# A change to a kernel

A Trainium2 kernel in raw Bass. Each change is traced through the code before it is run; then its result is given, and at the end why.

## The inputs

From the reference program:

~~~python
D_MODEL = 1024
BATCH = 1
SEQ = 256
DEPTH = 1
MEM_LEN = 256
EPS = 1e-6
M_HEADS = 4
M_DV = D_MODEL // 8
M_DQK = M_DV // 2
M_CONV = 4
M_CHUNK = 64
A_HEADS = 8
A_KV_HEADS = 2
A_DH = 64
WINDOW = 128
A_BLOCK = 128
X_HEADS = 4
X_DH = D_MODEL // X_HEADS
P_HEADS = 8
P_NKEYS = 128
P_EXPERTS = P_NKEYS * P_NKEYS
P_KEY_DIM = 128
P_TOPK = 16
P_TOKEN_BLOCK = 128
IN_SIZES = (M_HEADS * M_DQK, M_HEADS * M_DQK, M_HEADS * M_DV, M_HEADS * M_DV, M_HEADS, M_HEADS,
            A_HEADS * A_DH, A_KV_HEADS * A_DH, A_KV_HEADS * A_DH)
P_IN = sum(IN_SIZES)
MIX_WIDTH = M_HEADS * M_DV + A_HEADS * A_DH
PLE_DIM = 256
GLA_HEADS = 4
GLA_DK = D_MODEL // 8
GLA_DV = D_MODEL // 4
GLA_GATE_RANK = 16
GLA_GATE_TAU = 16.0
GLA_CHUNK = 64
MOBA_HEADS = 8
MOBA_DH = D_MODEL // 8
MOBA_BLOCK = 256
MOBA_TOPK = 3
MOBA_QCHUNK = 32
D_FF = 4 * D_MODEL
N_IN = sum(IN_SPLITS)
_drawn_inputs = setup_inputs
def setup_inputs(seed=0):
    out = dict(first_inputs(seed))
    for name, value in second_inputs(seed + 1).items():
        if name != "x":
            out[name + "_2"] = value
    return out
def setup_inputs(seed=0):
    import zlib
    import numpy as np
    out = dict(_drawn_inputs(seed))
    spreads = {}
    factors = {'g_mix': 3.775,
     'conv_b': 5.956,
     'b_igate': 200.0,
     'g_mhead': 7.543,
     'sinks': 6.415,
     'g_cross': 8.0,
     'g_mem': 8.0,
     'g_ffn': 8.0,
     'w_pq': 3.794,
     'sub_keys1': 3.843,
     'sub_keys2': 3.874,
     'expert_down': 4.24,
     'expert_up': 3.765,
     'g_final': 2.697,
     'norm_mix_2': 3.126,
     'gla_gate_b_2': 7.831,
     'gla_out_norm_2': 7.355,
     'moba_q_norm_2': 8.0,
     'moba_k_norm_2': 8.0,
     'norm_ple_2': 200.0,
     'norm_mlp_2': 8.0,
     'p_2': 6.369,
     'w_ple_gate_2': 8.0,
     'w_ple_2': 6.352}
    for name, (base, spread) in spreads.items():
        noise = np.random.default_rng([zlib.crc32(name.encode()), seed]).standard_normal(out[name].shape)
        drawn = base * np.exp(spread * noise) if base else spread * noise
        out[name] = __import__('jax').numpy.asarray(drawn.astype(out[name].dtype))
    for name, factor in factors.items():
        out[name] = (out[name] * factor).astype(out[name].dtype)
    return out
~~~

## The kernel

This version passes the check below. Parts that the changes do not touch are left out, as marked.

~~~python
from contextlib import ExitStack
import numpy as np
import concourse.bass as bass
from concourse import mybir
F32 = mybir.dt.float32
F32R = mybir.dt.float32r
I32 = mybir.dt.int32
U32 = mybir.dt.uint32
ALU = mybir.AluOpType
ACT = mybir.ActivationFunctionType
AX = mybir.AxisListType.X
EPS = 1e-6
# ... lines 13 to 16 left out
TILES = [("akv", 1, "f"), ("qk", 1, "f"), ("aq", 1, "f"), ("mv", 1, "t"), ("mo", 1, "t"), ("wo1", 2, "t"), ("xq", 2, "f"),
         ("xk", 2, "f"), ("xv", 2, "t"), ("xo", 2, "t"), ("pq", 4, "f"), ("gq", 1, "f"), ("gk", 1, "f"), ("gv", 2, "t"),
# ... lines 19 to 22 left out
for _name, _c, _ in TILES:
    FIRST[_name] = _n
    _n += 1 if _name == "akv" else 2 * _c
LAYERS = [("akv", 0), ("qk", 0), ("aq", 0), ("mv", 0), ("mo", 0), ("xk", 0), ("xk", 1), ("xv", 0), ("wo1", 0),
          ("wo1", 1), ("xv", 1), ("xq", 0), ("xq", 1), ("xo", 0), ("xo", 1), ("pq", 0), ("pq", 1), ("pq", 2),
# ... lines 28 to 39 left out
KIND = {name: kind for name, _, kind in TILES}
# ... lines 41 to 43 left out
    def __init__(self, sem, keys, by=1):
        dict.__init__(self)
        self.sem = sem
# ... lines 47 to 49 left out
def program(nc, A, out):
    ctx = ExitStack()
    with ctx:
        def sb(name, shape, dt=F32):
            return ctx.enter_context(nc.sbuf_tensor(name, shape, dt))
        def count(name, keys, by=1):
            return Count(ctx.enter_context(nc.semaphore(name)), keys, by)
# ... lines 57 to 59 left out
        X = sb("X", [128, 2, 1024])
# ... lines 61 to 73 left out
        ident = sb("ident", [128, 128])
# ... lines 75 to 102 left out
        def col(n):
            used_cols[0] += n
            assert used_cols[0] <= 352
            return st[:, used_cols[0] - n:used_cols[0]]
# ... lines 107 to 139 left out
        XG = pair(Bf[0])
# ... lines 141 to 143 left out
        GF = Bf[2][:, 1024:2048]
# ... lines 145 to 156 left out
        HG = XG
        dump = Bf[2][:, 0:1024]
        HS = [dump, GF]
# ... lines 160 to 190 left out
        LAST_XO, FIRST_PQ = NUM["xo", 1, 1], NUM["pq", 0, 0]
# ... lines 192 to 205 left out
        LEFT = {FIRST_PQ + 7: ("low", NUM["xo", 0, 0]), FIRST_PQ + 1: ("low", NUM["xo", 0, 1]),
                FIRST_PQ + 2: ("low", NUM["xo", 1, 0]), FIRST_PQ + 6: ("used", NUM["xo", 0, 0])}
# ... lines 208 to 218 left out
        norm = {key: (col(2), col(2), col(2)) for key in ("x", "mem", "h1", "x3", "x4")}
        norm.update({("h2", tb): (col(1), col(1), col(1)) for tb in range(2)})
        norm["hm"] = (col(8), col(8), col(8))
        for j in range(4):
            norm["bn", j] = (col(8), col(8), col(8))
            norm["o", j] = (col(2), col(2), col(2))
        den = col(8)
        swm_, sws, swk = ([col(4) for _ in range(4)] for _ in range(3))
# ... lines 227 to 233 stand in the diff
                                            "mem", "gb2", "bqk", "gffn", "gfin", "ggn", "gw2", "pT", "wple")}
        ld = {}
        for i in range(RING):
            ld.update(count(f"ring{i}", RINGED[i::RING], 16))
        ld[NUM["ple", 0, 0]] = at["wple"]
# ... lines 239 to 257 left out
        NORMS = ["x", "mem", "hm", "h1", ("h2", 0), ("h2", 1), ("final", 0), ("final", 1), ("bn", 0)]
        NORMS += [("o", j) for j in range(4)] + [("bn", j) for j in range(1, 4)] + ["x3", "x4"]
        sqs = count("sqs", [n for n in NORMS if n[0] != "bn"])
# ... lines 261 to 265 left out
        const = count("const", ["ident", "all"])
# ... lines 267 to 328 left out
        RES = [("wo1", k, tb) for k in range(2) for tb in range(2)] + [("xo", k, tb) for tb in range(2) for k in range(2)]
        RES += [(n, k, tb) for n in ("wo2", "dn") for k in range(2) for tb in range(2)]
        res = count("res", RES)
# ... lines 332 to 334 left out
        xpt = count("xpt", range(4))
        xgs = count("xgs", range(2))
        qsum = count("qsum", [0])
        scu = count("scu", range(8))
        idx = count("idx", ["best", (0, 0, 0)] + HT)
# ... lines 340 to 347 stand in the diff
        ats = count("ats", [0])
        sas = count("sas", [(n, hp) for n in range(3) for hp in range(2)])
        grg = count("grg", [(k, tb) for k in range(2) for tb in range(2)])
        ons = count("ons", [(tb, hp) for tb in range(2) for hp in range(2)])
        qns = count("qns", [(j, tb) for j in range(4) for tb in range(2)])
# ... lines 353 to 362 left out
        GROUPS = []
# ... lines 364 to 395 left out
        layer_groups("wo1", 0, lambda tb: res["wo1", 0, tb])
        pair_groups("sT", 3, lambda i: swt[i])
        GROUPS += [(("sV", 2), lo_part["att", 2])]
        layer_groups("wo1", 1, lambda tb: res["wo1", 1, tb])
# ... lines 400 to 403 left out
        GROUPS += [{"q": (("xq", p // 2, p % 2), xqs[p // 2, p % 2]), "S": (("XS", p), xex[p]),
                    "T": (("XT", p), xpt[p]), "V": (("XV", p), lo_part["o", p])}[s] for s, p in CROSS]
        GROUPS += [(("xo", 0, 0), res["xo", 0, 0]), (("xo", 1, 0), res["xo", 1, 0])]
        GROUPS += [(("h2T", 0, 0), lo_part["h2", 0, 0]), (("xo", 0, 1), res["xo", 0, 1])]
        GROUPS += [(("h2T", 0, 1), lo_part["h2", 0, 1]), (("xo", 1, 1), res["xo", 1, 1])]
# ... lines 409 to 415 stand in the diff
        GROUPS += [(("ple", tb, h), pws[tb, h]) for tb in range(2) for h in range(2)]
        GROUPS += [(("x2T", 0, k), lo_part["x2", 0, k]) for k in range(2)]
        GROUPS += [(("gv", 0, 0), gvs[0, 0])] + [(("x2T", 1, k), lo_part["x2", 1, k]) for k in range(2)]
        GROUPS += [(("gv", 1, 0), gvs[1, 0])]
        GROUPS += [(("gv", 0, 1), gvs[0, 1]), ("lr", glrs[0]), (("gv", 1, 1), gvs[1, 1])]
# ... lines 421 to 458 left out
        GROUPS += [(("yT", j), lo_part["y", j]) for j in range(2)] + [(("wo2", 0, 0), res["wo2", 0, 0])]
        GROUPS += [(("yT", j), lo_part["y", j]) for j in range(2, 4)] + [(("wo2", 0, 1), res["wo2", 0, 1])]
        layer_groups("wo2", 1, lambda tb: res["wo2", 1, tb])
# ... lines 462 to 464 left out
        for k in range(2):
            layer_groups("dn", k, lambda tb, k=k: res["dn", k, tb])
# ... lines 467 to 470 left out
        FIXED = {("xo", 0, 0): 4, ("xo", 1, 0): 5, ("xo", 0, 1): 6, ("xo", 1, 1): 7}
        for tb in range(2):
# ... lines 473 to 476 left out
        for tb in range(2):
# ... lines 478 to 488 left out
        for tb in range(2):
# ... lines 490 to 492 left out
        for key, freed in GROUPS:
            if key in FIXED:
                b = FIXED[key]
            elif key[0] == "acc":
# ... lines 497 to 572 left out
        for s, p in CROSS:
            if s == "q":
                f_marks("xq", p // 2, p % 2)
            else:
                MARKS += [("X" + s, p)]
        MARKS += [("xo", 0, 0), ("xo", 1, 0), ("h2T", 0, 0), ("low", 25), ("h2T", 0, 1), ("low", 26), ("low", 27),
                  ("pq", 0, 0), ("sc", 0, 0), ("used", 25), ("xo", 0, 1), ("used", 27), ("xo", 1, 1), ("h2T", 1, 0),
                  ("h2T", 1, 1), ("pq", 0, 1)]
        n = NUM["xo", 0, 0]
        assert n == 25
        USED.update({n: ("used", n), n + 1: ("xo", 0, 1), n + 2: ("used", n + 2), n + 3: ("xo", 1, 1),
                     FIRST_PQ: ("pq", 0, 1)})
        for h in range(8):
            for tb in range(2):
                for n in range(8):
                    i = 32 * h + 16 * tb + 2 * n
                    MARKS += [("ex", i), ("ex", i + 1)]
# ... lines 590 to 664 left out
        def ps_of(key):
            return banks[BANK[key][0]]
        block = ctx.enter_context(nc.Block())
        @block.sync
        def _(e):
            for tb in range(2):
                e.dma_start(X[:, tb, :], A["x"][tb * 128:tb * 128 + 128, :]).then_inc(at[f"x{tb}"][0], 16)
            for n in ASKED_FOR:
                name, k, h = HALVES[n]
                if (name, k, h) == ("xv", 0, 0):
                    e.dma_start(PWB[:, :], A["wple"]).then_inc(at["wple"][0], 16)
                    e.dma_start(pT[:, :, :], A["pT"]).then_inc(at["pT"][0], 16)
# ... lines 677 to 688 left out
            for k, tb, o, n in LAST:
                c = slice(k * 512 + o, k * 512 + o + n)
# ... lines 691 to 694 left out
        def _(e):
            e.memset(ident[:, :], 0.0).then_inc(gstep.sem)
# ... lines 697 to 730 left out
            for i in range(256):
# ... lines 732 to 738 left out
                if i == 2:
                    e.wait_ge(*pe["xo", 1, 1])
                if i == 6:
                    e.wait_ge(*pe["pq", 0, 1])
                if i >= NG:
                    e.wait_ge(*pe["ex", i - NG])
# ... lines 745 to 747 left out
            e.wait_ge(*pe["ex", 255])
# ... lines 749 to 752 left out
        def _(e):
# ... lines 754 to 818 left out
            def flip_block(key, name, k, tb):
                ps = bank((key, tb, k))
                e.wait_ge(*res[name, k, tb])
# ... lines 822 to 834 left out
            def flip(key, j, name):
                ps = bank((key, j))
                for tb in range(2):
                    e.wait_ge(*res[name, j // 2, tb])
                    for kk in range(2):
                        o = kk * 256 + tb * 128
                        m = e.transpose(ps[:, o:o + 128], X[:, tb, (2 * j + kk) * 128:(2 * j + kk + 1) * 128], ident[:, :])
                mark(m, (key, j))
            e.wait_ge(*gstep[1])
            for _ in range(22):
                e.matmul(banks[7][:, 0:128], ones[:, :], ones[:, :], start=True, stop=True)
            for j in range(4):
                turn("xT", j, X, [diags[:, 0, :], diags[:, 1, :]], [dg["x", 0], dg["x", 1]])
# ... lines 848 to 866 left out
            for tb in range(2):
                m = e.transpose(ps[:, tb * 128:tb * 128 + 128], avf[:, tb * 128:tb * 128 + 128], ident[:, :])
# ... lines 869 to 873 left out
            for z in range(2):
                m = e.matmul(ps[0:4, z * 256:z * 256 + 256], ident[0:8, 4 * z:4 * z + 4], gfe, start=True, stop=True)
# ... lines 876 to 881 left out
            for tb in range(2):
                for z, src in enumerate((aa, mm_)):
                    m = e.transpose(ps[:, 8 * tb + 4 * z:8 * tb + 4 * z + 4], src[:, tb * 128:tb * 128 + 128],
                                    ident[0:4, 0:4])
            mark(m, "acT")
            for j in range(4):
                ps = bank(("mT", j))
                for tb in range(2):
                    e.wait_ge(*dg["mem", tb])
                    for kk in range(2):
                        o = kk * 256 + tb * 128
                        m = e.transpose(ps[:, o:o + 128], mem[:, tb, (2 * j + kk) * 128:(2 * j + kk + 1) * 128], ident[:, :])
# ... lines 894 to 930 left out
            def head_turns(j):
                for i in (2 * j, 2 * j + 1):
                    ps = bank(("sT", i))
                    e.wait_ge(*swn[i])
                    for c in range(3):
                        m = e.transpose(ps[:, c * 128:c * 128 + 128], swP[i % 4][:, c * 128:c * 128 + 128], ident[:, :])
# ... lines 937 to 952 left out
            for j in range(2):
# ... lines 954 to 957 left out
                if j == 0:
                    e.wait_ge(*hmn[0])
                    for c in range(2):
                        ps = bank(("hmT", c))
                        for cc in range(2):
                            for tb in range(2):
                                m = e.transpose(ps[:, cc * 256 + tb * 128:cc * 256 + tb * 128 + 128],
                                                hm[:, tb, (2 * c + cc) * 128:(2 * c + cc + 1) * 128], ident[:, :])
# ... lines 966 to 980 left out
            for s, p in CROSS:
# ... lines 982 to 992 left out
                if s == "T":
                    ps = bank(("XT", p))
                    e.wait_ge(*xnm[p])
                    for mb in range(2):
                        for tb in range(2):
                            m = e.transpose(ps[:, mb * 256 + tb * 128:mb * 256 + tb * 128 + 128],
                                            xP[p % 3][:, tb * 256 + mb * 128:tb * 256 + mb * 128 + 128], ident[:, :])
# ... lines 1000 to 1012 left out
            for k in range(2):
                t_block("xo", k, 0, 0, oT, ot if k == 0 else None)
                mark(t_block("xo", k, 1, 0, oT, ot if k == 0 else None), ("xo", k, 0))
            def output_terms(k, h, terms):
                n = NUM["xo", k, h]
                e.wait_ge(*lo[n])
                w = [p[:, :].rearrange("p (k n) -> p k n", k=4) for p in PARTS[n]]
                ps = bank(("xo", k, 1)) if (h, terms[0]) == (0, 1) else ps_of(("xo", k, 1))
# ... lines 1021 to 1025 left out
            flip_block("h2T", "xo", 0, 0)
            mark(output_terms(0, 0, [1]), ("low", 25))
            flip_block("h2T", "xo", 1, 0)
# ... lines 1029 to 1050 left out
            e.wait_ge(*at["sk"])
            scores_block(0)
            mark(output_terms(0, 0, [2]), ("used", 25))
            mark(output_terms(0, 1, [0, 2]), ("xo", 0, 1))
            mark(output_terms(1, 0, [0, 2]), ("used", 27))
            mark(output_terms(1, 1, [1, 0, 2]), ("xo", 1, 1))
            def keep_warm(n):
                for _ in range(n):
                    e.matmul(banks[4][:, 0:128], ones[:, :], ones[:, :], start=True, stop=True)
            keep_warm(4)
            for k in range(2):
                flip_block("h2T", "xo", k, 1)
# ... lines 1063 to 1069 left out
            acc = [[bank(("acc", tb, h)) for h in range(2)] for tb in range(2)]
# ... lines 1071 to 1096 left out
            def turn_block(tb, k):
                ps = bank(("x2T", tb, k))
                e.wait_ge(*dg["x2", tb, k])
                for kk in range(4):
                    m = e.transpose(ps[:, kk * 128:kk * 128 + 128], HS[tb][:, (4 * k + kk) * 128:(4 * k + kk + 1) * 128],
                                    ident[:, :])
                mark(m, ("x2T", tb, k))
            for h in range(8):
                for tb in range(2):
                    for n in range(8):
                        for i in (32 * h + 16 * tb + 2 * n, 32 * h + 16 * tb + 2 * n + 1):
                            s = 16 * h + i % 16
                            e.wait_ge(*dgx[i])
                            e.wait_ge(*gath[i])
                            for hf in range(2):
                                m = e.matmul(acc[tb][hf][:, :], diags[:, i % 4, :],
                                             rows[i % NG][:, 1024 + 512 * hf:1536 + 512 * hf], start=(s == 0),
                                             stop=(s == 127))
# ... lines 1115 to 1120 stand in the diff
                            scores(SCORED[h, tb, n])
                        if (h, tb, n) in FEATURES:
                            features(*FEATURES[h, tb, n])
                        if (h, tb, n) == (7, 1, 4):
                            for k in range(2):
# ... lines 1126 to 1144 left out
            for hp in range(2):
                ps = bank(("z", hp))
                if hp == 0:
                    e.wait_ge(*glrs[0])
                    e.wait_ge(*at["gw2"])
# ... lines 1150 to 1169 left out
            for tb in range(2):
# ... lines 1171 to 1173 left out
                for h in range(4):
                    m = e.transpose(ps[:, h * 128:h * 128 + 128],
                                    klT[:, h * 256 + tb * 128:h * 256 + tb * 128 + 128], ident[:, :])
# ... lines 1177 to 1199 left out
            def turn_heads(j):
                for tb in range(2):
                    e.wait_ge(*qns[j, tb])
                for hp in range(2):
                    ps = bank(("bT", j, hp))
                    for c in range(2):
                        for tb in range(2):
                            h = 2 * hp + c
                            m = e.transpose(ps[:, c * 256 + tb * 128:c * 256 + tb * 128 + 128],
                                            QN[:, tb, h * 128:h * 128 + 128], ident[:, :])
# ... lines 1210 to 1242 left out
            for j in range(4):
                ps = bank(("oT2", j))
                for tb in range(2):
                    e.wait_ge(*ons[tb, j // 2])
                    for kk in range(2):
                        o = kk * 256 + tb * 128
                        m = e.transpose(ps[:, o:o + 128], oN[:, tb, (2 * j + kk) * 128:(2 * j + kk + 1) * 128],
                                        ident[:, :])
# ... lines 1251 to 1257 left out
            for h in range(11):
# ... lines 1259 to 1265 left out
                if 2 <= h < 10:
# ... lines 1267 to 1269 left out
                    for j in range(3):
                        m = e.transpose(ps[:, j * 128:j * 128 + 128], moP[p % 3][:, j * 128:j * 128 + 128], ident[:, :])
# ... lines 1272 to 1285 left out
            def turn_branches(j):
                ps = bank(("yT", j))
                for tb in range(2):
                    e.wait_ge(*wbs[j // 2, tb])
                    for kk in range(2):
                        o = kk * 256 + tb * 128
                        m = e.transpose(ps[:, o:o + 128], yg[:, tb, (2 * j + kk) * 128:(2 * j + kk + 1) * 128], ident[:, :])
# ... lines 1293 to 1314 left out
            for k in range(8):
                hf, r = k // 4, k % 4
                if r == 0:
                    pss = [bank(("dn", hf, tb)) for tb in range(2)]
                for h in range(2):
# ... lines 1320 to 1325 left out
                    for tb in range(2):
                        need = {2 * h + j: ulo[2 * r + h, j] for j in range(2)} if hf + tb == 0 else None
# ... lines 1328 to 1330 left out
                        if r == 3 and h == 1:
                            mark(m, ("dn", hf, tb))
# ... lines 1333 to 1340 left out
            for h in range(2):
# ... lines 1342 to 1344 left out
                for i, (_, tb, o, c) in enumerate(LAST[2:]):
# ... lines 1346 to 1354 left out
        def _(e):
# ... lines 1356 to 1385 left out
            def fetch(name, dst, src):
                e.dma_start(dst, src).then_inc(at[name][0], 16)
# ... lines 1388 to 1394 left out
            def sqrt(key):
                e.wait_ge(*var[key])
                v, ss = fin[key[1]][1:3] if key[0] == "final" else norm[key][1::-1]
                e.activation(ss, v, ACT.Sqrt).then_inc(root.sem)
            def square(key, src, *waits):
                for w in waits:
                    e.wait_ge(*w)
                e.activation(junk[:, 0, :], src[:, 0, :], ACT.Square, accum_out=norm[key][0][:, 0:1]).then_inc(sqs.sem)
# ... lines 1403 to 1407 left out
            square("x", X, at["x0"])
            sqrt("x")
            split_to(0)
            e.wait_ge(*at["gains"])
# ... lines 1412 to 1429 left out
            e.wait_ge(*at["thin"])
# ... lines 1431 to 1456 left out
            square("mem", mem, at["mem"])
# ... lines 1458 to 1492 left out
            def head_exps(j):
                e.wait_ge(*swm[j])
                for a in range(2):
                    P = swP[(2 * j + a) % 4]
                    for tb, (c0, c1) in enumerate(((0, 128), (128, 384))):
                        e.activation(P[:, c0:c1], P[:, c0:c1], ACT.Exp, bias=swm_[j][:, 2 * a + tb:2 * a + tb + 1],
                                     accum_out=sws[j][:, 2 * a + tb:2 * a + tb + 1])
# ... lines 1500 to 1509 left out
            for p in range(4):
                for tb in range(2):
                    e.wait_ge(*hnum[p, tb])
                    o = 1536 + 256 * (p % 2) + 128 * tb
                    m = e.activation(Bf[2 if p < 2 else 9][:, o:o + 128], hm[:, tb, p * 128:p * 128 + 128], ACT.Square,
                                     accum_out=norm["hm"][0][:, tb * 4 + p:tb * 4 + p + 1])
            m.then_inc(sqs.sem)
# ... lines 1517 to 1546 left out
            square("h1", X, res["wo1", 1, 0])
            sqrt("h1")
            def cross_exps(h):
                ps, P = ps_of(("XS", h)), xP[h % 3]
                e.wait_ge(*xmx[h])
                for tb in range(2):
                    m = e.activation(P[:, tb * 256:tb * 256 + 256], ps[:, tb * 256:tb * 256 + 256], ACT.Exp,
                                     scale=rs_[:, tb:tb + 1], bias=xmx_[h][:, tb:tb + 1], accum_out=xsm[h][:, tb:tb + 1])
# ... lines 1555 to 1565 left out
            fetch("gfin", GF, A["gfin"].partition_broadcast(128))
# ... lines 1567 to 1574 left out
            def square_block(tb):
                e.wait_ge(*res["xo", 1, tb])
                e.activation(XG[:, tb, :], X[:, tb, :], ACT.Square, accum_out=norm["h2", tb][0]).then_inc(sqs.sem)
# ... lines 1578 to 1605 left out
            def gates_exp(h, tb):
                gj = gw[:, tb, 16 * h:16 * h + 16]
                e.wait_ge(*gsub[h, tb])
                e.activation(gj, gj, ACT.Exp, accum_out=smx[:, 0:1]).then_inc(gexp.sem)
# ... lines 1610 to 1612 left out
            def row_diagonals(i, tb, s):
                e.wait_ge(*coef[i // 2])
                for z in range(2):
                    if i + z >= 4:
                        e.wait_ge(*pe["ex", i + z - 4])
                    e.activation(diags[:, (i + z) % 4, :], ident[:, :], ACT.Copy,
                                 scale=av_[:, tb, s + z:s + z + 1]).then_inc(dgx.sem)
            gates_exp(0, 0)
            e.activation(small[:, 61:62], epsc[:, :], ACT.Gelu)
            row_gelu(0, 0, 0)
            row_diagonals(0, 0, 0)
            e.wait_ge(*pe["pq", 0, 1])
            e.activation(qhT[:, :, 128:256], ps_of(("pq", 0, 1))[:, 0:256].rearrange("p (c t) -> p c t", c=2),
# ... lines 1626 to 1635 stand in the diff
                ps = ps_of(("x2T", tb, k))
                for kk in range(4):
                    m = e.activation(XT[0][:, 4 * k + kk, tb * 128:tb * 128 + 128], ps[:, kk * 128:kk * 128 + 128],
                                     ACT.Copy, scale=gains[:, 4, 4 * k + kk:4 * k + kk + 1])
                m.then_inc(hi_part.sem)
# ... lines 1641 to 1643 left out
            def first_block(n):
# ... lines 1645 to 1649 left out
                if n == 2:
                    sqrt(("final", 0))
# ... lines 1652 to 1654 left out
            for h in range(8):
                for tb in range(2):
                    for n in range(8):
# ... lines 1658 to 1663 left out
                        if (h, tb, n) == (7, 0, 3):
                            split_to(NUM["ple", 0, 0])
                            part(("p", 0), pR[0][:, :, :], pT[:, :, :], at["pT"])
# ... lines 1667 to 1686 left out
            sqrt(("final", 1))
# ... lines 1688 to 1701 left out
            e.wait_ge(*at["gb2"])
# ... lines 1703 to 1734 left out
            def squares(j):
                name, k = BN[j]
                for tb in range(2):
                    e.wait_ge(*pe[name, k, tb])
                    e.activation(SQ[:, tb, :], ps_of((name, k, tb))[:, :], ACT.Square).then_inc(bsq.sem)
# ... lines 1740 to 1759 left out
            e.wait_ge(*at["bqk"])
            turned_heads(0)
            split_to(n + 8)
            for j in range(4):
                tb, hp = j // 2, j % 2
                ps, ss = ps_of(("oN", tb, hp)), norm["o", j][0]
                e.wait_ge(*pe["oN", tb, hp])
                for c in range(2):
                    m = e.activation(klT[:, c * 256:c * 256 + 256], ps[:, c * 256:c * 256 + 256], ACT.Square,
                                     accum_out=ss[:, c:c + 1])
                m.then_inc(sqs.sem)
# ... lines 1771 to 1808 left out
            for h in range(11):
                gated(h)
                if h < 8:
                    P = moP[h % 3]
                    e.wait_ge(*mom_s[h])
                    for tb, (c0, c1) in enumerate(((0, 128), (128, 384))):
                        m = e.activation(P[:, c0:c1], P[:, c0:c1], ACT.Exp, bias=mom[h][:, tb:tb + 1],
                                         accum_out=mos[h][:, tb:tb + 1])
# ... lines 1817 to 1840 left out
            square("x3", X, res["wo2", 1, 0])
            sqrt("x3")
            for k in range(8):
                for h in range(2):
                    c = slice(4 * (k % 2) + 2 * h, 4 * (k % 2) + 2 * h + 2)
# ... lines 1846 to 1863 left out
            square("x4", X, res["dn", 1, 0])
# ... lines 1865 to 1873 left out
        def _(e):
# ... lines 1875 to 1880 left out
            def settle(ins):
                e.wait_ge(*step(ins))
# ... lines 1883 to 1903 left out
            def square(src, acc, dump):
                settle(e.tensor_tensor_reduce(dump, src, src, 1.0, 0.0, ALU.mult, ALU.add, acc))
            def variance(key, n):
                ss, v, q = norm[key]
                e.tensor_scalar(v, ss, 1.0 / n, EPS, ALU.mult, ALU.add).then_inc(var.sem)
# ... lines 1909 to 1911 left out
            def inverse(key):
                ss, v, q = norm[key]
# ... lines 1914 to 1918 left out
                e.tensor_tensor(ss, ss, q, ALU.mult).then_inc(inv.sem)
                e.wait_ge(*inv[key])
            def token_norm(key, src):
                square(src[:, 1, :], norm[key][0][:, 1:2], junk[:, 1, :])
                e.wait_ge(*sqs[key])
# ... lines 1924 to 1926 left out
            def residual(name, k, tb):
                e.wait_ge(*pe[name, k, tb])
                x = X[:, tb, k * 512:k * 512 + 512]
                e.tensor_tensor(x, ps_of((name, k, tb))[:, :], x, ALU.add).then_inc(res.sem)
            e.wait_ge(*at["x1"])
            token_norm("x", X)
            e.wait_ge(*const["ident"])
# ... lines 1934 to 1942 left out
            e.wait_ge(*at["convw"])
            e.wait_ge(*at["convb"])
# ... lines 1945 to 1960 left out
            e.wait_ge(*at["bif"])
            ps = ps_of("gateT")
            e.tensor_scalar(ip, ps[0:4, 0:256], bif[:, 0:1], None, ALU.add)
            e.tensor_scalar(z_, ps[0:4, 256:512], bif[:, 1:2], None, ALU.add).then_inc(gpre.sem)
# ... lines 1965 to 1971 left out
            e.tensor_tensor(mm_, bb, MM, ALU.add).then_inc(gates.sem)
            e.memset(V1[:, :, :, 128:129], 1.0).then_inc(vone.sem)
            split_to(9)
            e.wait_ge(*at["mem"])
# ... lines 1976 to 1980 left out
            e.wait_ge(*at["gmh"])
# ... lines 1982 to 1986 left out
            e.wait_ge(*at["sinks"])
# ... lines 1988 to 1990 left out
            for h in range(4):
# ... lines 1992 to 1994 left out
                e.tensor_tensor(d[:, 0:128], ps[:, 0:128], CT[:, :], ALU.add)
                e.tensor_tensor(d[:, 256:384], ps[:, 128:256], CT[:, :], ALU.add)
# ... lines 1997 to 1999 left out
                e.scalar_tensor_tensor(gbuf[h % 3], ps_of(("S", h))[:, 0:384], 0.125, d, ALU.mult,
                                       ALU.mult).then_inc(gms.sem)
                if h in (0, 1, 3):
                    split_to(12 + h - h // 3)
            def head_max(j):
# ... lines 2005 to 2008 left out
                for a in range(2):
                    P, ps = swP[(2 * j + a) % 4], ps_of(("sS", 2 * j + a))
                    e.tensor_tensor_reduce(P[:, 0:128], ps[:, 0:128], M1[:, 128:256], 0.125, NEG, ALU.add, ALU.max,
                                           mx[:, 2 * a:2 * a + 1])
                    m = e.tensor_tensor_reduce(P[:, 128:384], ps[:, 128:384], M1[:, :], 0.125, NEG, ALU.add, ALU.max,
# ... lines 2014 to 2018 left out
            def head_norm(j):
                sm = sws[j]
                e.wait_ge(*swe[j])
                settle(e.tensor_tensor(sm, sm, swk[j], ALU.add))
# ... lines 2023 to 2028 left out
            def att(j):
                part(("att", j), mixT, slice(4 + j, 5 + j), ps_of(("sV", j))[:, 0:256].unsqueeze(1))
# ... lines 2031 to 2042 left out
            e.wait_ge(*sqs["hm"])
# ... lines 2044 to 2055 left out
            for c in range(2):
                part(("hm", c), mixT, slice(2 * c, 2 * c + 2), half_ps(("hmT", c)))
# ... lines 2058 to 2079 left out
            e.wait_ge(*res["wo1", 1, 1])
            token_norm("h1", X)
# ... lines 2082 to 2112 left out
            part(("o", 0), oT, slice(0, 2), half_ps(("XV", 0)))
            cross_turned(3)
            for p in range(1, 4):
                part(("o", p), oT, slice(2 * p, 2 * p + 2), half_ps(("XV", p)))
            split_to(FIRST_PQ)
            def turned(tb, k):
                e.wait_ge(*hi_part["h2", tb, k])
                ps = ps_of(("h2T", tb, k))
                for kk in range(4):
                    j, c = 4 * k + kk, slice(tb * 128, tb * 128 + 128)
# ... lines 2123 to 2125 left out
            for k in range(2):
                residual("xo", k, 0)
            for k in range(2):
                turned(0, k)
            e.wait_ge(*sqs["h2", 0])
# ... lines 2131 to 2134 left out
            e.tensor_tensor(qhT[:, :, 0:128], y[:, :, 0, :], qhT[:, :, 0:128], ALU.add).then_inc(qsum.sem)
# ... lines 2136 to 2156 left out
            def candidates(h, tb):
# ... lines 2158 to 2164 left out
                s = step(e.tensor_tensor(cand.rearrange("p (a b) -> p a b", a=16),
                                         vt[:, 0, :].unsqueeze(2).to_broadcast([128, 16, 16]),
                                         vt[:, 1, :].unsqueeze(1).to_broadcast([128, 16, 16]), ALU.add))
                yield
                return s
            def experts(h, tb, a, b, bits=4):
# ... lines 2171 to 2188 left out
                s = step(e.tensor_reduce(si[:, :, a:b], eq[:, :, a:b, 0:w], AX, ALU.add))
                yield
                e.wait_ge(*s)
                s = step(e.scalar_tensor_tensor(ei[:, a:b], si[:, 0, a:b], 128.0, si[:, 1, a:b], ALU.mult, ALU.add))
# ... lines 2193 to 2214 left out
            def first_experts():
# ... lines 2216 to 2223 left out
                e.scalar_tensor_tensor(eidx[:, 0, 0:1], it[:, 0, 0:1], 128.0, it[:, 1, 0:1], ALU.mult,
                                       ALU.add).then_inc(idx.sem)
                settle(e.tensor_tensor(cand2[:, 0:64].rearrange("p (a b) -> p a b", a=8),
                                       vts[:, 0, 0:8].unsqueeze(2).to_broadcast([128, 8, 8]),
                                       vts[:, 1, 0:8].unsqueeze(1).to_broadcast([128, 8, 8]), ALU.add))
# ... lines 2229 to 2231 left out
                for _ in experts(0, 0, 1, 8, 3):
# ... lines 2233 to 2235 left out
            def first_sums():
# ... lines 2237 to 2249 left out
                settle(e.tensor_tensor(cand.rearrange("p (a b) -> p a b", a=16),
                                       vts[:, 0, :].unsqueeze(2).to_broadcast([128, 16, 16]),
                                       vts[:, 1, :].unsqueeze(1).to_broadcast([128, 16, 16]), ALU.add))
# ... lines 2253 to 2257 left out
            def scaled(tb):
                e.scalar_tensor_tensor(XG[:, tb, :], X[:, tb, :], norm["h2", tb][0], GB[:, :], ALU.mult,
                                       ALU.mult).then_inc(xgs.sem)
            first_experts()
            residual("xo", 0, 1)
            first_sums()
            residual("xo", 1, 1)
            e.wait_ge(*at["gffn"])
            scaled(0)
            turned(1, 0)
            turned(1, 1)
            first_rest()
            e.wait_ge(*sqs["h2", 1])
            variance(("h2", 1), 1024)
            e.wait_ge(*xgs[0])
# ... lines 2273 to 2290 stand in the diff
                e.tensor_scalar(v[:, 1:2], v[:, 1:2], 1.0 / 1024, EPS, ALU.mult, ALU.add).then_inc(var.sem)
            def final_root(tb):
                _, v, r, q, both = fin[tb]
                e.wait_ge(*root["final", tb])
                settle(e.reciprocal(r, r))
                settle(e.tensor_tensor(q, v, r, ALU.mult))
                settle(e.tensor_tensor(q, q, r, ALU.mult))
                settle(e.tensor_scalar(q, q, -0.5, 1.5, ALU.mult, ALU.add))
                e.tensor_tensor(r, r, q, ALU.mult).then_inc(inv.sem)
                e.wait_ge(*inv["final", tb])
                settle(e.tensor_tensor(both, r[:, 0:1], r[:, 1:2], ALU.mult))
                for k in range(2):
                    c = slice(512 * k, 512 * k + 512)
                    e.tensor_scalar(HS[tb][:, c], HG[:, tb, c], both, None, ALU.mult).then_inc(dg.sem)
            def final_scale(tb):
                e.tensor_scalar(X[:, tb, :], HG[:, tb, :], fin[tb][2][:, 0:1], None, ALU.mult)
            def final_turned(tb, k):
                e.wait_ge(*hi_part["x2", tb, k])
                ps = ps_of(("x2T", tb, k))
                for kk in range(4):
                    j, c = 4 * k + kk, slice(tb * 128, tb * 128 + 128)
                    m = e.scalar_tensor_tensor(XT[1][:, j, c], ps[:, kk * 128:kk * 128 + 128], gains[:, 4, j:j + 1],
                                               XT[0][:, j, c].bitcast(F32), ALU.mult, ALU.subtract)
# ... lines 2314 to 2321 stand in the diff
                if n == 3:
                    final_root(0)
                if n == 4:
                    final_scale(0)
                if n >= 5 and n < 7:
                    final_turned(0, n - 5)
            ahead = rest()
            for h in range(8):
                for tb in range(2):
                    if h + tb > 0:
                        e.wait_ge(*ready[h, tb])
                    for n in range(8):
                        i, s = 32 * h + 16 * tb + 2 * n, 16 * h + 2 * n
                        for z in range(2):
                            R = rows[(i + z) % NG]
                            e.wait_ge(*gath[i + z])
                            m = e.tensor_tensor_reduce(R[:, 0:1024], R[:, 0:1024], XG[:, tb, :], 1.0, 0.0, ALU.mult,
                                                       ALU.add, av_[:, tb, s + z:s + z + 1])
                        m.then_inc(dot.sem)
                        if i == 0:
                            for _ in weights(0, 0):
# ... lines 2343 to 2347 left out
                        if i == 0:
                            for _ in experts(0, 0, 8, 16):
# ... lines 2350 to 2358 left out
                        for _ in range(ops):
# ... lines 2360 to 2362 left out
                        if (h, tb, n) == (7, 0, 4):
                            split_to(NUM["ple", 0, 0])
                            part(("p", 0), pR, slice(0, 2), pT[:, :, :])
                        if (h, tb) == (7, 1):
                            first_block(n)
            n = NUM["gv", 0, 0]
            assert parted[0] == n
            parted[0] += 1
            w = PARTS[n]
# ... lines 2372 to 2378 stand in the diff
            final_root(1)
            split_to(n + 2)
            for k in range(2):
                final_turned(1, k)
            final_scale(1)
            split_to(n + 5)
# ... lines 2385 to 2387 left out
            e.tensor_tensor_scan(lfb, scanm, zb, 0.0, ALU.mult, ALU.add).then_inc(lfs.sem)
            for h in range(2):
                c = slice(h * 512, h * 512 + 512)
# ... lines 2391 to 2409 left out
            def head_norm(j):
                name, k = BN[j]
                ss = norm["bn", j][0]
                for tb in range(2):
                    e.wait_ge(*bsq[j, tb])
                    m = e.tensor_reduce(ss[:, 4 * tb:4 * tb + 4], SQ[:, tb, :].rearrange("p (h d) -> p h d", h=4), AX,
                                        ALU.add)
# ... lines 2417 to 2420 left out
                for tb in range(2):
                    e.tensor_tensor(QN[:, tb, :].rearrange("p (h d) -> p h d", h=4),
                                    ps_of((name, k, tb))[:, :].rearrange("p (h d) -> p h d", h=4),
                                    ss[:, 4 * tb:4 * tb + 4].unsqueeze(2).to_broadcast([128, 4, 128]),
                                    ALU.mult).then_inc(qns.sem)
            e.wait_ge(*at["ggn"])
# ... lines 2427 to 2434 left out
            for n in range(3):
                for hp in range(2):
# ... lines 2437 to 2440 left out
                    else:
                        e.wait_ge(*ets["dec"])
                        e.wait_ge(*sas[n - 1, hp])
                        for c in range(2):
                            h = 2 * hp + c
                            m = e.scalar_tensor_tensor(SA[n][:, h * 256:h * 256 + 256],
                                                       SA[n - 1][:, h * 256:h * 256 + 256],
                                                       dec[:, h * 4 + n:h * 4 + n + 1], ps[:, c * 256:c * 256 + 256],
                                                       ALU.mult, ALU.add)
# ... lines 2450 to 2456 left out
            for j in range(4):
                tb, hp = j // 2, j % 2
                ps = ps_of(("oN", tb, hp))
                e.wait_ge(*sqs["o", j])
# ... lines 2461 to 2474 left out
            for j in range(4):
                part(("oN", j), oT2, slice(2 * j, 2 * j + 2), half_ps(("oT2", j)))
            def gated(i):
                name, k, h = GATED[i]
                if name == "wa" and h:
                    c = slice(k * 512, k * 512 + 512)
# ... lines 2481 to 2486 left out
            for h in range(11):
                if h < 8:
# ... lines 2489 to 2493 left out
                    e.tensor_tensor_reduce(P[:, 0:128], ps[:, 0:128], b[:, 128:256], SC, NEG, ALU.add, ALU.max,
                                           mx[:, 0:1])
                    e.tensor_tensor_reduce(P[:, 128:384], ps[:, 128:384], b, SC, NEG, ALU.add, ALU.max,
# ... lines 2497 to 2507 left out
                if h >= 3 and h % 2 == 0:
                    p = h - 3
                    part(("m", p // 2), mT_, slice(p - 1, p + 1), half_ps(("mV", p // 2)))
            gated(11)
            for k in range(2):
                c = slice(k * 512, k * 512 + 512)
                split_to(NUM["wb", k, 0] + 3)
                if k == 1:
                    for j in range(2):
                        part(("y", j), yR, slice(2 * j, 2 * j + 2), half_ps(("yT", j)))
                for tb in range(2):
# ... lines 2519 to 2522 left out
                    e.tensor_tensor(yg[:, tb, c], yg[:, tb, c], tmp[:, tb, c], ALU.add).then_inc(wbs.sem)
                split_to(NUM["wb", k, 1] + 3)
            for j in range(2, 4):
                part(("y", j), yR, slice(2 * j, 2 * j + 2), half_ps(("yT", j)))
# ... lines 2527 to 2538 left out
            e.wait_ge(*res["wo2", 1, 1])
            token_norm("x3", X)
            settle(e.tensor_tensor(rsq, norm["x3"][0], norm["x3"][0], ALU.mult))
            for k in range(8):
                for h in range(2):
                    c = slice(4 * (k % 2) + 2 * h, 4 * (k % 2) + 2 * h + 2)
                    u = U[k // 2]
                    e.wait_ge(*rlu[k, h])
                    for i in range(2):
                        m = e.tensor_tensor(rel[h][:, i, :], ps_of(("up", k, h, i))[:, 0:256], rel[h][:, i, :], ALU.add)
# ... lines 2549 to 2554 left out
            def down(k, tb):
                e.wait_ge(*pe["dn", k, tb])
                x = X[:, tb, k * 512:k * 512 + 512]
                e.scalar_tensor_tensor(x, ps_of(("dn", k, tb))[:, :], rsq[:, tb:tb + 1], x, ALU.mult,
                                       ALU.add).then_inc(res.sem)
# ... lines 2560 to 2573 left out
            e.wait_ge(*res["dn", 1, 1])
            token_norm("x4", X)
            e.wait_ge(*pws[1, 1])
            for k, tb, o, n in LAST:
                c = slice(k * 512 + o, k * 512 + o + n)
# ... lines 2579 to 2581 left out
                e.tensor_tensor(y, y, X[:, tb, c], ALU.add).then_inc(pgo.sem)
            assert parted[0] == len(HALVES)
def layout(inp):
# ... lines 2585 to 2605 left out
    src = {"qk": w[:, 0:512], "aq": aq, "mv": w[:, 512:1024], "mo": w[:, 1024:1536], "wo1": wo,
           "xq": g["w_xq"][0], "xk": g["w_xk"][0], "xv": g["w_xv"][0], "xo": g["w_xo"][0], "pq": g["w_pq"][0]}
    v = g["w_in_2"][0]
    at = 0
    for name, n in (("gq", 512), ("gk", 512), ("gv", 1024), ("lr", 16), ("gr", 1024), ("bq", 1024), ("bk", 1024),
                    ("bv", 1024), ("ga", 1024), ("gb", 1024)):
        src[name] = v[:, at:at + n]
        at += n
# ... lines 2614 to 2616 left out
    wt = np.stack([t for name, _, kind in TILES for t in halves(src[name], kind)])
    thin = np.concatenate([w[:, 1536:1544], src["lr"]], axis=1)
    return {
# ... lines 2620 to 2625 left out
        "sinks": g["sinks"][0][order], "gmh": g["g_mhead"][0], "gffn": g["g_ffn"][0], "gfin": g["g_final"],
# ... lines 2627 to 2631 left out
        "ex": np.concatenate([g["expert_down"][0], g["expert_up"][0]], axis=1),
# ... lines 2633 to 2645 left out
~~~

## The check

Each version is built for the chip and then run in the instruction-level simulator with its race detector on. The run must end, and the outputs must be finite and agree with the reference within bounds. A version can fail by a data race, a semaphore race, a deadlock, NaN or inf, wrong values, a read of memory that it has not written, or a refusal by the build. The simulator fills memory that was never written with NaN and refuses most reads of bytes that still belong to an earlier tile.

## Change 1, to the kernel above

~~~diff
--- before.py
+++ after.py
@@ -227,7 +227,7 @@
         nsink = col(16)
         rs_, rn_ = col(2), col(2)
         xmx_, xsm = ([col(2) for _ in range(4)] for _ in range(2))
-        fin = [(col(2), col(2), col(2), col(2), col(1)) for _ in range(2)]
+        fin = [(col(3), col(2), col(2), col(2), col(1)) for _ in range(2)]
         mom, mos = ([col(2) for _ in range(8)] for _ in range(2))
         rsq = col(2)
         at = {n: landed(f"c_{n}") for n in ("x0", "x1", "gains", "convw", "convb", "bif", "sinks", "gmh", "sk", "thin",
@@ -340,8 +340,7 @@
         gsub = count("gsub", HT)
         dot = count("dot", range(128))
         coef = count("coef", range(128))
-        h3 = count("h3", [(tb, h) for tb in range(2) for h in range(2)])
-        hgs = count("hgs", range(2))
+        hgs = count("hgs", [(tb, h) for tb in range(2) for h in range(2)])
         lfs = count("lfs", [0, 1])
         gqs = count("gqs", range(2))
         kds = count("kds", ["kd", "kl"])
@@ -409,7 +408,7 @@
         GROUPS += [(("pq", 0, 0), qsum[0]), (("sc", 0, 0), sc_read[0])]
         GROUPS += [(("h2T", 1, k), lo_part["h2", 1, k]) for k in range(2)]
         GROUPS += [(("pq", 0, 1), qhs[0])]
-        GROUPS += [(("acc", tb, h), h3[tb, h]) for tb in range(2) for h in range(2)]
+        GROUPS += [(("acc", tb, h), sqs["final", tb]) for tb in range(2) for h in range(2)]
         GROUPS += [(("sc", 0, 1), scs[0, 1])]
         for h in range(1, 8):
             GROUPS += [(("pq", h), qhs[h]), (("sc", h), scs[h])]
@@ -1115,6 +1114,11 @@
                             mark(m, ("ex", i))
                         if (h, tb, n) == (0, 0, 0):
                             scores_block(1)
+                        if (h, n) == (3, 4):
+                            e.wait_ge(*res["xo", 1, tb])
+                            for hf in range(2):
+                                e.matmul(acc[tb][hf][:, :], ident[:, :], X[:, tb, hf * 512:hf * 512 + 512], start=False,
+                                         stop=False)
                         if (h, tb, n) in PIECES:
                             piece(*PIECES[h, tb, n])
                         if (h, tb, n) in SCORED:
@@ -1626,10 +1630,12 @@
                          ACT.Copy).then_inc(qhs.sem)
             scores_block(1)
             def final_sum(tb):
-                e.wait_ge(*h3[tb, 1])
-                e.activation(dump, X[:, tb, :], ACT.Square, accum_out=fin[tb][0][:, 0:1])
+                for h in range(2):
+                    e.wait_ge(*hgs[tb, h])
+                    e.activation(dump[:, h * 512:h * 512 + 512], ps_of(("acc", tb, h))[:, :], ACT.Square,
+                                 accum_out=fin[tb][0][:, 2 * h:2 * h + 1])
             def final_gained(tb):
-                e.wait_ge(*hgs[tb])
+                e.wait_ge(*hgs[tb, 1])
                 e.activation(GB[:, :], HG[:, tb, :], ACT.Square, accum_out=fin[tb][0][:, 1:2]).then_inc(sqs.sem)
             def final_turned(tb, k):
                 e.wait_ge(*pe["x2T", tb, k])
@@ -2273,18 +2279,16 @@
             def rest():
                 for g in range(1, 16):
                     yield from topk(g // 2, g % 2)
-            def residual_sum(tb):
+            def gain_sum(tb):
+                e.wait_ge(*at["gfin"])
                 e.wait_ge(*pe["ex", 239 + 16 * tb])
                 for h in range(2):
-                    x = X[:, tb, h * 512:h * 512 + 512]
-                    e.tensor_tensor(x, ps_of(("acc", tb, h))[:, :], x, ALU.add).then_inc(h3.sem)
-            def gain_sum(tb):
-                e.wait_ge(*at["gfin"])
-                e.wait_ge(*h3[tb, 1])
-                e.tensor_tensor(HG[:, tb, :], X[:, tb, :], GF, ALU.mult).then_inc(hgs.sem)
+                    c = slice(h * 512, h * 512 + 512)
+                    e.tensor_tensor(HG[:, tb, c], ps_of(("acc", tb, h))[:, :], GF[:, c], ALU.mult).then_inc(hgs.sem)
             def final_var(tb):
                 ss, v, r, _, _ = fin[tb]
                 e.wait_ge(*sqs["final", tb])
+                settle(e.tensor_tensor(ss[:, 0:1], ss[:, 0:1], ss[:, 2:3], ALU.add))
                 settle(e.tensor_scalar(v[:, 0:1], ss[:, 0:1], 1.0 / 1024, EPS, ALU.mult, ALU.add))
                 settle(e.reciprocal(r[:, 0:1], v[:, 0:1]))
                 settle(e.tensor_tensor(v[:, 1:2], ss[:, 1:2], r[:, 0:1], ALU.mult))
@@ -2314,8 +2318,6 @@
                 m.then_inc(lo_part.sem)
             def first_block(n):
                 if n == 0:
-                    residual_sum(0)
-                if n == 1:
                     gain_sum(0)
                 if n == 2:
                     final_var(0)
@@ -2372,7 +2374,6 @@
             for c, ready_hi, m in ((slice(0, 1024), gv_hi[0], gv_lo), (slice(1024, 2048), hi[n], lo)):
                 e.wait_ge(*ready_hi)
                 e.tensor_tensor(w[1][:, c], loaded(n)[:, c], w[0][:, c].bitcast(F32), ALU.subtract).then_inc(m.sem)
-            residual_sum(1)
             gain_sum(1)
             split_to(n + 1)
             final_var(1)
~~~

### Trace

1. The diff, hunk by hunk.
- `fin`: its first column group grows from 2 to 3 for each tb.
- Semaphores: `h3` goes, and `hgs` gets four keys `(tb, h)`.
- GROUPS: the acc banks are freed by `sqs["final", tb]` instead of `h3[tb, h]`.
- TensorE: at `(h, n) == (3, 4)`, a wait on `res["xo", 1, tb]` and two matmuls of `ident` with X into `acc[tb][hf]`.
- ScalarE: `final_sum` squares the two acc banks in halves into `dump`, with sums in fin columns 0 and 2. `final_gained` waits `hgs[tb, 1]`.
- VectorE: `residual_sum` goes. `gain_sum` multiplies acc by GF into HG by halves, and `final_var` adds columns 0 and 2.
- `first_block`: `gain_sum(0)` moves to n == 0. After the loop only `gain_sum(1)` is called.

2. Does `assert used_cols[0] <= 352` still hold? The printed col calls before the change give:
- norm: 5·6 + 2·3 + 24 + 4·(24 + 6) = 180
- den: 8, giving 188
- the three softmax lists: 48, giving 236
- nsink: 16, giving 252
- rs_ and rn_: 4, giving 256
- cross maxima and sums: 16, giving 272
- fin: 18, giving 290
- mom and mos: 32, giving 322
- rsq: 2, giving 324

The change makes it 326, so 26 columns remain for any calls on lines left out. The sum leaves room; a hidden call could consume it, but none is printed.

3. Is the added accumulation placed inside an open group? `start=(s == 0)` and `stop=(s == 127)`, with s = 16h + i % 16. For tb=0 the block follows i=104 and 105, so s=56 and 57; for tb=1 it follows i=120 and 121, with the same s. Each bank saw start at h=0 (i=0 or i=16) and sees stop at i=239 or i=255. `start=False, stop=False` adds onto set bits. By the Trainium skill's PSUM page, a matmul without `first_mm` accumulates where the bit is set, and a first matmul clears the bank's bits. No other start falls in these banks while acc holds them. The residual is added exactly once per tb and half.

4. Are the operands right? `ident` is [128,128], so ident.T @ X[:, tb, 512 columns] is that X block, token rows on partitions, matching the `acc[tb][hf]` layout that the old `residual_sum` added into. N=512 fp32 fills one bank. ident and X are both F32, already paired in transposes.

5. Is X final when TensorE reads it? RES lists xo as tb outer and k inner, so `res["xo", 1, tb]` follows `res["xo", 0, tb]` on VectorE. The residual calls issue xo 0 0, xo 1 0, xo 0 1, xo 1 1, the same order. Both halves have landed by the wait. The next printed write of X is `final_scale(tb)`. VectorE reaches it after `e.wait_ge(*pe["ex", 239 + 16 * tb])`, and matmuls complete in program order, so the read at h=3 lies behind it. Both the read after write and the write after read are ordered.

6. Do unmarked matmuls disturb pe counts? They carry no increment and do not assign `m`. `mark(m, ("ex", i))` ran before them, and later pieces mark their own instruction. The MARKS sequence stays the same.

7. `gain_sum(0)` runs after the n=0 dots of (7, 1). It waits for ex 239, the last of tb=0, then reads bank (0,0) and writes HG[:, 0, 0:512], incrementing hgs to 1; then bank (0,1), incrementing to 2. For tb=1 the values are 3 and 4, in key order. HG is XG; the last use of XG[:, 0, :] was the dots of (7, 0), on VectorE. Their results fed coef and the diagonals behind ex 239, so they had completed. The same chain through ex 255 covers tb=1. Each multiply has one PSUM input, which VectorE allows.

8. Can VectorE and ScalarE meet in one PSUM bank? ScalarE's h=0 square waits `hgs[tb, 0]`, after VectorE has finished bank (tb,0); VectorE may then be in bank (tb,1). ScalarE enters that bank only after `hgs[tb, 1]`. TensorE during (7, 1) accumulates into the other tb's two banks. No collision appears.

9. Is a bank freed too early? ScalarE's queue is strict FIFO, and `final_gained` follows `final_sum` in the sum's use: its increment of `sqs["final", tb]` comes after both PSUM squares and after `hgs[tb, 1]`, hence after VectorE's reads. The freed wait covers both readers. The two calls in `first_block` on ScalarE are on lines left out; the old column 0 also reached `final_var` through this same sqs.

10. Can freeing later close a cycle? For tb=0, sqs needs ex 239, `gain_sum(0)` at n=0 and ScalarE's first block; `row_diagonals` waits only on ex i−4. If TensorE stopped after ex 241 for a freed bank, ScalarE could still build diagonals up to i=245, since those need ex 241 at most. VectorE meanwhile posts hgs without TensorE's later work, and a step earlier than before. For tb=1, sqs follows ex 255 and `gain_sum(1)`, which waits on gfin and pe only. Which group next takes each acc bank, and ScalarE's order around `sqrt(("final", 1))`, are on lines left out. No printed line forms a cycle.

11. `dump` is HS[0]; does `final_sum(1)` overwrite it while TensorE transposes tb=0? The old wait `h3[1, 1]` and the new `hgs[1, 0]` both sit behind ex 255. The printed block at `(7, 1, 4)` loops k before ex 255, but its body is left out. The protection is as strong as it was. For tb=0, DVE writes HS[0] only after `root["final", 0]`, behind sqs.

12. Arithmetic: columns 0 and 2 receive disjoint half sums and column 1 the gained square. `settle` completes the add of ss[:,0:1] and ss[:,2:3] before the scale by 1/1024. All three columns are written before the sqs increment. GF for tb=1 is read before `final_root(1)` overwrites it on the same queue, with settled steps and a ScalarE round trip between.

13. Does anything still need the sum in X? `final_scale` overwrites all of X[:, tb, :] from HG, and the later residuals start from that. No printed line names `h3` or a bare `hgs[tb]`.

14. The riskiest access is ScalarE's new read of the acc banks beside VectorE's, closed by `e.wait_ge(*hgs[tb, h])` and the sqs release. What is left is bank allocation and columns on unprinted lines. The forecast is a pass.

Verdict before the run: it passes the check (chance of passing: 82 in 100).

### Result

The version passed the check. It also gave the right result on a Trainium2 chip.

## Why change 1 passed

A near version failed with a data race:

~~~text
PsumBankConflict: PSUM bank conflict (core 0): Activation READ(ps4) and the earlier DVE READ(ps4) both use PSUM bank 4, partitions 0-31, and nothing orders them: the earlier instruction is DVE instruction #1368 and engine Activation is only synchronized with DVE instructions through #1367.
Prior Instruction I-11316 : DVE TensorTensor wait:S[pe]>=361 out=[dt.float32@B0_set:[[2048, 128], [1, 512]]] in=[dt.float32@ps4_set:[[512, 128], [1, 512]], dt.float32@B2_set+1024:[[2048, 128], [1, 512]]] op=AluOpType.mult  update:S[hgs]++1
[cut]
~~~

From that version to this one:

~~~diff
--- before.py
+++ after.py
@@ -1631,6 +1631,6 @@
             scores_block(1)
             def final_sum(tb):
-                e.wait_ge(*pe["ex", 239 + 16 * tb])
                 for h in range(2):
+                    e.wait_ge(*hgs[tb, h])
                     e.activation(dump[:, h * 512:h * 512 + 512], ps_of(("acc", tb, h))[:, :], ACT.Square,
                                  accum_out=fin[tb][0][:, 2 * h:2 * h + 1])
~~~

The riskiest place is where two engines read the same acc bank. `gain_sum(tb)` on VectorE reads `ps_of(("acc", tb, h))`, and `final_sum(tb)` on ScalarE squares the same bank. The line that keeps them apart is `e.wait_ge(*hgs[tb, h])`: ScalarE enters half h only after VectorE's multiply of that half has posted its increment, while VectorE may already be in the other half's bank.

The near version had `e.wait_ge(*pe["ex", 239 + 16 * tb])` there instead. That is the same TensorE event `gain_sum` waits for, so it orders both readers after the matmuls but not against each other. Its message names this pair: DVE instruction #1368, a `TensorTensor` mult of ps4 that updates `hgs`, against an Activation read of ps4, with ScalarE synchronized only through #1367.

The deciding rule is that no two engines may use one PSUM bank and quadrant unordered, reads included. The message states it for this pair, and the Trainium skill's PSUM page says that ScalarE-read with VectorE-read raises the collision on silicon.

The other new risk, adding the residual with `start=False, stop=False`, holds because those matmuls fall between s == 0 and s == 127, after `res["xo", 1, tb]`.

The trace in hindsight. The forecast was right. Step 8 decided it: it asks whether VectorE and ScalarE can meet in one bank and closes it with `hgs[tb, 0]` and `hgs[tb, 1]`; step 14 names the same access as the riskiest.

One sentence of step 10 is false: `row_diagonals` does not wait only on ex i−4, since it first runs `e.wait_ge(*coef[i // 2])`. Diagonals up to i=245 therefore also need those `coef` increments, which are on lines left out. The column sum recounts to 324 before and 326 after, and the added matmuls do follow s = 56 and 57 for both tb.

Steps 2, 9, 10 and 11 rested in part on left-out lines: further `col` calls, ScalarE's calls in `first_block`, which group next takes each acc bank, and the body at `(7, 1, 4)`. The pass settles that the build accepts the columns and that this run met no deadlock and no reported race there.

To carry over. When a change makes two engines read a PSUM bank that one read before, check that one reader waits on the other's completion for that bank; a shared wait on the TensorE producer orders neither against the other.
